# A change to a kernel

A Trainium2 kernel in Tile. Each change is traced through the code before it is run; then its result is given, and at the end why.

## The inputs

From the reference program:

~~~python
D_MODEL = 1024
BATCH = 1
SEQ = 256
DEPTH = 2
N_A = DEPTH // 2
N_B = DEPTH - N_A
LRU_WIDTH = D_MODEL
LRU_HEADS = 8
LRU_BLOCK = LRU_WIDTH // LRU_HEADS
LRU_CONV = 4
LRU_C = 8.0
N_HEADS = 8
HEAD_DIM = D_MODEL // N_HEADS
Q_BLOCK = 128
D_FF = 3 * D_MODEL
FFN_CONV = 3
DN_ALPHA = (2 * DEPTH) ** 0.25
DN_BETA = (8 * DEPTH) ** -0.25
LN_EPS = 1e-5
GRID_W = 64
CTX_LEN = 256
A_GROUPS = 4
A_GROUP_DIM = 128
A_WIDTH = A_GROUPS * A_GROUP_DIM
B_WIDTH = 512
CONV_WIDTH = 31
CONV_PAD = (CONV_WIDTH - 1) // 2
AB_IN = A_WIDTH + 2 * B_WIDTH
AB_MIX = A_WIDTH + B_WIDTH
C_HEADS = 4
C_KV_HEADS = 2
C_GROUP = C_HEADS // C_KV_HEADS
C_HEAD_DIM = 128
C_WIDTH = C_HEADS * C_HEAD_DIM
C_KV_WIDTH = C_KV_HEADS * C_HEAD_DIM
D_HEADS = 4
D_NOPE = 128
D_ROPE = 64
D_V = 128
Q_LORA = 384
KV_LORA = 256
D_WIDTH = D_HEADS * D_V
CD_IN = C_WIDTH + 2 * C_KV_WIDTH + Q_LORA + KV_LORA + D_ROPE
CD_MIX = C_WIDTH + D_WIDTH
ROPE_THETA = 10000.0
N_GROUPS = 4
EXPERTS_PER_GROUP = 8
TOP_K = 2
def setup_inputs(seed=0):
    out = dict(first_inputs(seed))
    for name, value in second_inputs(seed + 1).items():
        if name != "x":
            out[name + "_2"] = value
    return out
def setup_inputs(seed=0):
    import zlib
    import numpy as np
    out = dict(_drawn_inputs(seed))
    spreads = {}
    factors = {'lru_b_in': 3.617,
     'lru_conv_b': 4.266,
     'lru_b_gates': 8.0,
     'lru_b_out': 6.014,
     'ffn_conv_b': 6.565,
     'ctx_2': 3.014,
     'norm_mix_g_2': 3.889,
     'conv_b_2': 7.22,
     'conv_norm_g_2': 5.1,
     'q_norm_g_2': 8.0,
     'k_norm_g_2': 8.0,
     'cq_norm_g_2': 8.0,
     'ckv_norm_g_2': 8.0,
     'router_grp_b_2': 8.0,
     'router_exp_b_2': 5.64}
    for name, (base, spread) in spreads.items():
        noise = np.random.default_rng([zlib.crc32(name.encode()), seed]).standard_normal(out[name].shape)
        drawn = base * np.exp(spread * noise) if base else spread * noise
        out[name] = __import__('jax').numpy.asarray(drawn.astype(out[name].dtype))
    for name, factor in factors.items():
        out[name] = (out[name] * factor).astype(out[name].dtype)
    return out
~~~

## The kernel

This version passes the check below. Parts that the changes do not touch are left out, as marked.

~~~python
import math
from contextlib import ExitStack
import numpy as np
import concourse.bass as bass
import concourse.tile as tile
from concourse import mybir
from concourse._compat import with_exitstack
F32 = mybir.dt.float32
F32R = mybir.dt.float32r
I32 = mybir.dt.int32
AF = mybir.ActivationFunctionType
ALU = mybir.AluOpType
AX = mybir.AxisListType
PSUM = bass.MemoryType.PSUM
P = 128
D = 1024
T = 256
# ... lines 18 to 134 left out
class _K:
    RING = 5
    SPLITS = 4
    def __init__(self, ctx, tc, a):
# ... lines 139 to 146 left out
        pool = lambda name, bufs, **kw: ctx.enter_context(tc.tile_pool(name=name, bufs=bufs, **kw))
        self.const = c = pool("const", 1)
        self.rings = [[pool("ring", self.RING), self.RING]]
        self.ps = pool("ps", 1, space=PSUM)
# ... lines 151 to 192 left out
    def enter(self, name, side=None):
        p = self.tc.tile_pool(name=name, bufs=1, side=side)
# ... lines 195 to 198 left out
    def enter_ring(self, n, side="right", free=None):
        name = f"ring{len(self.rings) + 1}"
        p = self.tc.tile_pool(name=name, bufs=n, side=side)
# ... lines 202 to 208 left out
    def tile(self, pool, shape, dt=F32, tag=None, bufs=1):
        return self.open[pool][1].tile(shape, dt, name=tag, tag=tag, bufs=bufs)
    def pt(self, tag="mm"):
        return self.ps.tile([P, 512], F32, name=tag, tag=tag, bufs={"mm": 3, "acc": 4, "mod": 1}[tag])
# ... lines 213 to 330 left out
        mm = self.nc.tensor.matmul
# ... lines 332 to 340 left out
    def tap(self, eng, out, src, w, new, act=False):
        nc = self.nc
        if eng is nc.vector:
            eng.scalar_tensor_tensor(out, src, w, out, op0=ALU.mult, op1=ALU.add)
            return
        t = new()[:, :src.shape[1]]
        if act:
            nc.scalar.activation(t, src, AF.Copy, scale=w)
        else:
            eng.tensor_scalar(t, src, w, 0.0, op0=ALU.mult, op1=ALU.add)
        eng.tensor_tensor(out, out, t, op=ALU.add)
# ... lines 352 to 377 left out
        ps = self.pt()[:, :w.shape[1]]
# ... lines 379 to 389 left out
        at = lambda a, k: a[k // 4][:, k % 4] if isinstance(a, list) else a[:, k]
# ... lines 391 to 440 left out
    def __init__(self, K, src, n, eps, tag="mm"):
        self.K, self.src, self.n, self.eps, self.tag = K, src, n, eps, tag
# ... lines 443 to 462 left out
        ps = self.st[:, o:o + 2 * m].rearrange("p (t j) -> p t j", j=m)
# ... lines 464 to 473 left out
        self.K.nc.tensor.matmul(r, lhsT=self.K.ones, rhs=self.d.rearrange("p t j -> p (t j)"), start=True, stop=True)
        return r
class _TwoNorms(_Rms):
    def __init__(self, K, i):
        super().__init__(K, K.x, KC, LN_EPS, "acc")
# ... lines 479 to 504 left out
        self.K.nc.tensor.matmul(bb, lhsT=self.K.ones, rhs=self.b2[:, 0:1], start=True, stop=True)
# ... lines 506 to 518 left out
class _Box:
    def __init__(self, K, pool):
        self._K, self._pool, self._t = K, pool, {}
    def new(self, name, shape, dt=F32, tag=None, bufs=1):
        self._t[name] = self._K.tile(self._pool, shape, dt, tag or name, bufs)
        return self._t[name]
    def __getattr__(self, name):
        return self._t[name]
def _block_out(K, B, name, oh, ol, bias=None):
# ... lines 528 to 531 left out
    def one(ci):
        def fn(h, wh, wl):
            m = 2 * ci + h
            ps = K.pt("acc")[:, :T]
# ... lines 536 to 542 left out
def _residual(K, B, ps, m, bias=None):
# ... lines 544 to 546 left out
        nc.vector.scalar_tensor_tensor(x, x, DN_ALPHA, ps, op0=ALU.mult, op1=ALU.add)
# ... lines 548 to 553 left out
    K.nc.tensor.matmul(B.sy, lhsT=K.ones, rhs=K.x[:, m], start=m == 0, stop=m == KC - 1)
def _lru(K, X):
    nc = K.nc
    K.add(lambda: K.enter("mix"))
    B = _Box(K, "mix")
# ... lines 559 to 581 left out
    def signal(ci):
        def fn(h, wh, wl):
# ... lines 584 to 586 left out
            pj = B.new("pj", [P, T], bufs=3)
            nc.scalar.activation(pj, ps, AF.Identity, bias=K.v("lru_b_in", 8 + j))
            eng = nc.gpsimd if h else nc.vector
            eng.tensor_scalar(B.xb[:, j], pj, K.v("lru_conv_w", 24 + j), K.v("lru_conv_b", j),
                              op0=ALU.mult, op1=ALU.add)
            for s in (1, 2, 3):
                K.tap(eng, B.xb[:, j, s:], pj[:, :T - s], K.v("lru_conv_w", (3 - s) * 8 + j),
                      lambda: B.new("tap", [P, T], bufs=2))
# ... lines 595 to 693 left out
def _ffn(K, l, X):
    nc = K.nc
    K.add(lambda: K.enter("ffn"))
    B = _Box(K, "ffn")
    def up(f):
        def fn(h, wh, wl):
# ... lines 700 to 709 left out
            hv = B.new(f"hv{f}", [P, 2, T], tag="hv", bufs=3)
# ... lines 711 to 729 left out
    def cut(f):
        g, k = f // 8, f % 8
        if k == 0:
            B.new(f"gh{g}", [P, 8, T], F32R, tag="gh", bufs=2)
            B.new(f"gl{g}", [P, 8, T], F32R, tag="gl", bufs=2)
# ... lines 735 to 737 left out
    def down(g, ci):
        def fn(h, wh, wl):
            if g == 0 and h == 0:
                B._t[f"acc{ci}"] = K.pt("acc")
            if g == 2 and h == 0 and ci == 0:
                X._t["sy"] = K.pt()[:, :T]
            ps = B._t[f"acc{ci}"][:, h * T:(h + 1) * T]
# ... lines 745 to 751 left out
            if g == 2 and h == 1:
                for i in range(2):
                    _residual(K, X, B._t[f"acc{ci}"][:, i * T:(i + 1) * T], 2 * ci + i)
# ... lines 755 to 765 left out
def _stick(K, X):
    nc = K.nc
    mm = nc.tensor.matmul
    K.add(lambda: K.enter("mix"))
    B = _Box(K, "mix")
# ... lines 771 to 781 left out
    def values(ci):
        def fn(h, wh, wl):
            if h == 0:
                B._t["pv"] = [K.pt("acc")[:, :256], K.pt("acc")[:, :256]]
# ... lines 786 to 792 left out
    def score(h):
        def fn():
# ... lines 795 to 799 left out
            u = B.new(f"u{h}", [P, W], tag="u", bufs=3)
            b = B.new(f"b{h}", [P, W], tag="b", bufs=8)
# ... lines 802 to 820 left out
    def output(h):
        def fn():
# ... lines 823 to 826 left out
            o = K.pt("acc")[:, :T]
# ... lines 828 to 895 left out
                nc.tensor.matmul(K.pm[32 * j:32 * j + 32], lhsT=K.sc[:, k], rhs=w[:, j * 512:(j + 1) * 512],
                                 start=k == 0, stop=k == KC - 1, skip_group_check=True, tile_position=(0, 32 * j))
            if k == KC - 1:
                s = K.tile("sm", [P, 512], F32, "sq", 2)
                nc.scalar.activation(s, K.pm, AF.Copy)
                t = K.pt("mod")
                for b in range(4):
                    nc.tensor.transpose(t[:, b * P:b * P + P], s[:, b * P:b * P + P], K.ident)
                tv = t.rearrange("p (b j s) -> p j b s", b=4, j=4)
                o = slice(g * 16, g * 16 + 16)
                for r in range(2):
                    nc.vector.tensor_tensor(K.mod[l][:, r, o].rearrange("p (j b) -> p j b", j=4), tv[:, :, :, r],
                                            K.v("mod_b_2", l * 48 + g * 16, 16).rearrange("p (j b) -> p j b", j=4),
                                            op=ALU.add)
        return fn
    for g in range(3):
        for k in range(KC):
            K.addw("mod_w_2", (l * 3 + g) * 8 + k, one(g, k), "raw", to)
def _modulate(K, src, l, r, which, gain, pool, parts=None, out=None, tmp=None, rms=None):
    nc = K.nc
    summed = rms is not None
    rms = rms or _Rms(K, src, KC, RMS_EPS)
    box = {}
    b = lambda k: K.mod[l][:, r, which * 8 + k:which * 8 + k + 1]
    def first():
        s = box["s"] = K.tile(pool, [P, 8], F32, "msc")
        nc.vector.scalar_tensor_tensor(s, K.mod[l][:, r, (which + 1) * 8:(which + 2) * 8], 1.0, gain,
                                       op0=ALU.add, op1=ALU.mult)
        if summed:
            rms.root(WARM[0])
            return
        rms.square(0)
        rms.square(1)
    def second():
        rms.add(0)
        rms.square(2)
        rms.add(1)
        rms.square(3)
    def third():
        rms.add(2)
        rms.add(3)
        rms.root()
    def scale(k0):
        def fn():
            if k0 == 0:
                box["r"] = rms.row()
                if summed:
                    K.warm(WARM[1])
            ks = range(k0, k0 + 4)
            g = lambda k: box["s"][:, k:k + 1]
            new = tmp or (lambda k: K.tile(pool, [P, T], F32, "mt", 3))
            if parts is not None:
                K.affine(ks, src, g, box["r"], b, new, *parts())
                return
            for k in ks:
                t = new(k)
                nc.vector.scalar_tensor_tensor(t, src[:, k], g(k), box["r"], op0=ALU.mult, op1=ALU.mult)
                nc.scalar.activation(out(k), t, AF.Identity, bias=b(k))
        return fn
    return ([first] if summed else [first, second, third]) + [scale(0), scale(4)]
def _fourier(K, src, r, pool, to, conv, sums=None):
    nc = K.nc
    mm = nc.tensor.matmul
    B = _Box(K, pool)
    def begin():
        B.new("hh", [P, KC, T], F32R)
        B.new("hl", [P, KC, T], F32R)
        B.new("u", [P, 4, T + 30])
        B.new("cv", [P, 4, T])
        B._t["cg"] = B.new("cg", [P, 4, T]) if conv else B.cv
        B.new("fa", [P, 4, T])
        B.new("taps", [P, 124])
        nc.vector.tensor_scalar_mul(B.taps, K.v("conv_w_2", 0, 124), 0.5)
        nc.gpsimd.memset(B.u[:, :, 0:15], 0.0)
        nc.gpsimd.memset(B.u[:, :, T + 15:], 0.0)
    def tap(eng, out, j, k, first):
        def fn():
            w = B.taps[:, k * 4 + j:k * 4 + j + 1]
            win = B.u[:, j, k:k + T]
            if first:
# ... lines 976 to 982 stand in the diff
            ps = K.pt()[:, :T]
            K.lin(ps, wh, wl, B.hh, B.hl)
            if h == 0:
                B.new("sg", [P, T])
                nc.scalar.activation(B.sg, ps, AF.Tanh, scale=0.5)
            else:
                nc.vector.scalar_tensor_tensor(B.u[:, j, 15:15 + T], B.sg, 1.0, ps, op0=ALU.add, op1=ALU.mult)
                for k in range(31):
                    e = k >= conv
                    K.later[e].append(tap((nc.vector, nc.gpsimd)[e], B.cg if e else B.cv, j, k, k in (0, conv)))
        return fn
    def transform_in(ci):
        def fn(h, wh, wl):
            ps = K.pt()[:, :T]
            K.lin(ps, wh, wl, B.hh, B.hl)
            nc.scalar.activation(B.fa[:, 2 * ci + h], ps, AF.Copy)
        return fn
    def transform_rows(g):
        def fn():
            if g == 0:
                B.new("ch", [P, KC, T], F32R, tag="hh")
                B.new("cl", [P, KC, T], F32R, tag="hl")
            ps = K.pt()
            for t in range(2):
                mm(ps[:, t * 256:t * 256 + 256], lhsT=B.fa[:, g, t * P:t * P + P], rhs=K.dft[:, 0:256],
                   start=True, stop=True)
            B.new(f"ab{g}", [P, 2, 2, P], tag="ab", bufs=2)
            nc.scalar.activation(B._t[f"ab{g}"].rearrange("p t c j -> p (t c j)"), ps, AF.Copy)
# ... lines 1011 to 1017 stand in the diff
                    mm(ps, lhsT=ab[:, t, c], rhs=K.dft[:, 256 + c * 512 + t * 256:512 + c * 512 + t * 256],
                       start=t + c == 0, stop=t + c == 2)
            K.parts(B.ch[:, g], B.cl[:, g], ps)
        return fn
    rms = _Rms(K, lambda: B.cv, 4, RMS_EPS)
    done = _Rms(K, src, KC, RMS_EPS, "acc")
    def gather():
        for q in K.later:
            while q:
                q.pop(0)()
        for q in range(2):
            if conv:
                qs = slice(2 * q, 2 * q + 2)
                nc.vector.tensor_add(B.cv[:, qs], B.cv[:, qs], B.cg[:, qs])
            rms.square(q)
    def root():
        rms.add(0)
        rms.add(1)
        rms.root()
    def norm():
        rs = rms.row()
        for j in range(4):
            nc.vector.scalar_tensor_tensor(B.cv[:, j], B.cv[:, j], K.v("conv_norm_g_2", j), rs,
                                           op0=ALU.mult, op1=ALU.mult)
            nc.scalar.activation(B.cv[:, j], B.cv[:, j], AF.Silu)
            K.parts(B.ch[:, 4 + j], B.cl[:, 4 + j], B.cv[:, j])
    def out(part, ci):
        def fn(h, wh, wl):
            for i in range(2):
                m = 4 * ci + 2 * h + i
                c = slice(i * P, i * P + P)
                ps = K.pt()[:, :T]
                K.lin3(ps, lambda k: wh[:, k, c], lambda k: wl[:, k, c], lambda k: B.ch[:, 4 * part + k],
                       lambda k: B.cl[:, 4 * part + k], 4)
                nc.vector.scalar_tensor_tensor(src[:, m], ps, K.mod[0][:, r, 16 + m:17 + m], src[:, m],
                                               op0=ALU.mult, op1=ALU.add)
            if part == 1 and conv:
                q = 2 * ci + h
                done.square(q)
                if q > 0:
                    done.add(q - 1)
        return fn
    def drain(n=1):
        if to is None:
            K.drain(5 * n, 3 * n)
    def weights(*args, **kw):
        n = len(K.steps)
        K.addw(*args, to=to, **kw)
        if to is None:
            last = K.steps.pop()
            drain()
            K.fill()
            K.steps.append(last)
            drain()
    K.add(begin, to)
    def here():
        if to is None:
            K.fill()
    for fn in _modulate(K, src, 0, r, 0, K.v("norm_mix_g_2", 0, 8), pool, parts=lambda: (B.hh, B.hl), rms=sums):
        K.add(fn, to)
        here()
    for j in range(4):
        weights("w_in_ab_2", j, signal(j))
        here()
    for ci in range(2):
        weights("w_in_ab_2", 4 + ci, transform_in(ci))
        here()
    for g in range(5):
        if g < 4:
            K.add(transform_rows(g), to)
        if g > 0:
            K.add(transform_cols(g - 1), to)
        drain()
        here()
    for ci in range(2):
        weights("w_out_ab_2", ci, out(0, ci), kind=(4, 256))
        here()
    for fn in (gather, root, norm):
        K.add(fn, to)
        here()
# ... lines 1098 to 1100 left out
    if conv:
        K.add(lambda: done.add(KC // 2 - 1))
    return done
def _attention(K, sums):
    nc = K.nc
    mm = nc.tensor.matmul
    O = _Box(K, "mx")
    B = _Box(K, "my")
# ... lines 1109 to 1114 left out
        K.rope = B.new("rope", [P, P + 4 * T])
# ... lines 1116 to 1124 left out
        ps = K.pt()[:, :o.stop - o.start]
# ... lines 1126 to 1132 left out
    def rope(out, src, t):
        ps = K.pt("acc")[:, :T]
        mm(ps, lhsT=K.rope[:, :P], rhs=src, start=True, stop=True)
        s = B.new("rs", [P, T], bufs=2)
# ... lines 1137 to 1147 left out
    def queries(h):
        def fn(_, wh, wl):
# ... lines 1150 to 1153 left out
            q = B.new("qg", [P, T], bufs=2)
# ... lines 1155 to 1179 left out
    def keys(h):
        def fn(_, wh, wl):
# ... lines 1182 to 1185 left out
            k = B.new("qg", [P, T], bufs=2)
# ... lines 1187 to 1210 left out
    def spread(j):
        return K.diagonal(B.ky[:, 4 * j:4 * j + 4], B.new("dk", [P, 4, P], bufs=2))
    def row():
        ps = K.pt()
        mm(ps, lhsT=K.ones, rhs=B.ds.pop(0).rearrange("p t j -> p (t j)"), start=True, stop=True)
# ... lines 1216 to 1227 left out
    def rope_key(_, wh, wl):
        ps = project(wh, wl, slice(0, N))
        B.new("kr", [P, N])
        k = B.new("qg", [P, T], bufs=2)
# ... lines 1232 to 1234 left out
    def values(h, wh, wl):
        if h == 0:
            B._t["pv"] = [K.pt("acc")[:, :256] for _ in range(4)]
# ... lines 1238 to 1245 left out
        ps = K.pt()[:, :T]
# ... lines 1247 to 1254 left out
    def rope_q(h, wh, wl):
        if h == 0:
            B.new("qr", [P, 2, T])
        q = B.new("qg", [P, T], bufs=2)
# ... lines 1259 to 1278 left out
    def score(i):
        def fn():
# ... lines 1281 to 1285 left out
            if h < 4:
                B.z.append(K.pt("acc"))
                mm(B.z[0], lhsT=B.qT[:, h, o], rhs=B.kT[:, h // 2], start=True, stop=True)
            elif h % 2 == 0:
                for j in range(2):
                    B.z.append(K.pt("acc"))
# ... lines 1292 to 1297 left out
            s = B.new("s3", [P, 3], bufs=4)
# ... lines 1299 to 1327 left out
    def out(ci):
        def fn(h, wh, wl):
            if h == 0:
                B._t[f"po{ci}"] = K.pt("acc")
# ... lines 1332 to 1406 left out
class _Moe:
    def __init__(self, K, l, srcs):
        self.K, self.l, self.srcs = K, l, srcs
# ... lines 1410 to 1415 left out
        K = self.K
# ... lines 1417 to 1422 left out
    def tokens(self, i, pool, tags, to=None, keep=False, rms=None, then=None, spare=None):
        K, l = self.K, self.l
# ... lines 1425 to 1446 left out
        def flip(t):
            def fn():
                h, lo = self.h2[2 * i + t]
                for n in range(2):
                    ps = K.pt("mm" if t + n == 2 else "acc")
# ... lines 1452 to 1474 left out
    def experts(self, i, rms=None, side=None, tail=None):
        K, l, srcs, NT = self.K, self.l, self.srcs, self.NT
        nc = K.nc
        mm = nc.tensor.matmul
        N = NT * P
        B = _Box(K, "moe")
# ... lines 1481 to 1542 left out
        def places():
            v = nc.vector
            ps = R._t["ps"] = K.pt("acc")
# ... lines 1546 to 1607 left out
        def lot(hs, i, xk, ws):
            gu = K.pt("acc")
# ... lines 1610 to 1639 left out
        at = lambda c: slice(c * CAP, c * CAP + CAP)
# ... lines 1641 to 1656 left out
        def give(ps, d, share=False):
            for i, (src, r) in enumerate(srcs):
                if share and i < len(srcs) - 1:
                    K.tap(nc.gpsimd, src[:, d], ps[:, i * T:(i + 1) * T], K.mod[l][:, r, 40 + d:41 + d],
# ... lines 1661 to 1664 left out
        def combine(half, yh, yl, PT):
            n = 512 // N
            for i in range(4 // n):
                ps = K.pt("acc" if i == 3 else "mm")
# ... lines 1669 to 1690 left out
        def more_gate_up(Pm, wt, ws, parts):
# ... lines 1692 to 1704 left out
            gu = K.pt("acc")
# ... lines 1706 to 1717 left out
        def more_project(parts, ws):
            hT, PT, wsl = parts
            ps = K.pt("acc")[:2 * LOT]
# ... lines 1721 to 1750 left out
        def second_begins(p):
            def fn(*ws):
                gu = B._t["gu"] = K.pt("acc")
# ... lines 1754 to 1758 left out
        def second(p):
            def fn(*ws):
# ... lines 1761 to 1770 left out
                PT, wsl = B._t["slots"] = B.new("PT", [P, N], F32R), B.new("wsl", [P, 1], bufs=2)
# ... lines 1772 to 1776 left out
        def down_begins(p, turns):
            def fn(*ws):
# ... lines 1779 to 1781 left out
                B._t["ys"] = [K.pt("acc"), K.pt("acc")]
# ... lines 1783 to 1797 left out
        def last():
# ... lines 1799 to 1809 left out
            ps = [pair(j, slice(N - T, N), "acc") for j in range(4)]
# ... lines 1811 to 1824 left out
            if len(srcs) > 1:
                ps.append(pair(3, slice(0, T), "acc"))
            src, r = srcs[0]
            for j, p in enumerate(ps):
                for i in range(2):
                    d = 2 * j + i
                    K.tap(nc.gpsimd, src[:, d], p[:, i * T:i * T + T], K.mod[l][:, r, 40 + d:41 + d], more_new, act=True)
# ... lines 1832 to 1898 left out
    K = _K(ctx, tc, a)
# ... lines 1900 to 1923 left out
        K.enter_ring(2, free=1)
        K.SPLITS = 3
        later.enter()
        K.enter("wp", "right")
        K.hold_lows = True
# ... lines 1929 to 1952 left out
~~~

## The check

Each version is built for the chip and then run in the instruction-level simulator with its race detector on. The run must end, and the outputs must be finite and agree with the reference within bounds. A version can fail by a data race, a semaphore race, a deadlock, NaN or inf, wrong values, a read of memory that it has not written, or a refusal by the build. The simulator fills memory that was never written with NaN and refuses most reads of bytes that still belong to an earlier tile. Tile gives a tile its slot at its first write; tiles of one tag take their slots in the order in which the code first writes them, while other ready work may be reordered; a deadlock over slots is found when the kernel is built.

## Change 1, to the kernel above

~~~diff
--- before.py
+++ after.py
@@ -976,7 +976,7 @@
                 bias = K.v("conv_b_2", j) if k == 0 else 0.0
                 eng.tensor_scalar(out[:, j], win, w, bias, op0=ALU.mult, op1=ALU.add)
             else:
-                K.tap(eng, out[:, j], win, w, lambda: B.new("tap", [P, T], bufs=2), act=conv > 0)
+                K.tap(eng, out[:, j], win, w, lambda: B.new("tap", [P, T], bufs=5 if conv else 2), act=conv > 0)
         return fn
     def signal(j):
         def fn(h, wh, wl):
@@ -1011,7 +1011,7 @@
         return fn
     def transform_cols(g):
         def fn():
-            ps = K.pt()[:, :T]
+            ps = K.pt("acc" if conv else "mm")[:, :T]
             ab = B._t[f"ab{g}"]
             for t in range(2):
                 for c in range(2):
~~~

### Trace

1. Hunk one, in `_fourier.tap`: the scratch tile "tap" (pool `pool`, shape [P, T] fp32) goes from `bufs=2` to `bufs=5 if conv else 2`. Hunk two, in `transform_cols`: `K.pt()[:, :T]` becomes `K.pt("acc" if conv else "mm")[:, :T]`, so four PSUM tiles (g = 0..3) move from tag "mm" (3 banks) to tag "acc" (4 banks) when `conv` is nonzero.

2. Space for hunk one. Each tap tile is 256 × 4 = 1024 bytes per partition. Three more slots add 3 KiB in the call that has `conv` nonzero. Among the other tiles of that box: "hh" and "hl" 8 KiB each, "u" 4 × 286 × 4 = 4576 bytes, "cv", "cg" and "fa" 4 KiB each. The sizes of rings, constants and the enclosing pools are left out, so the total cannot be formed; growth is small.

3. Is `bufs` consistent within one pool and tag? `B.new("tap", ...)` reaches `self.open[pool][1].tile(shape, dt, name=tag, tag=tag, bufs=bufs)`. Within one `_fourier` call `conv` is a constant, so every request states the same number. A second `_fourier` call with `conv == 0` would state 2; whether it shares a pool instance is not printed. `_lru` uses "tap" with `bufs=2` in its own "mix" entry. No printed line mixes 5 and 2 in one open pool.

4. Who uses the tap tile? In `K.tap`, `eng is nc.vector` returns before `new()`. Only gpsimd calls it, for e = 1, k > conv. `t = new()[:, :src.shape[1]]` has width T = 256; ScalarE writes all of it with `AF.Copy, scale=w`, and GpSimd reads all of it in `tensor_tensor(out, out, t)`. With five slots, taps 1 to 5 take fresh slots and tap 6 takes the first again after its one reader. Each tile is written before its read, and releases follow from that reader. The sum into `cg[:, j]` stays one chain on the same operands in the same order.

5. PSUM capacity. The pool has mm 3, acc 4, mod 1: 8 tiles of 512 fp32, 2 KiB each, so all eight banks. "acc" keeps `bufs=4` through the dictionary in `pt`; no ninth bank is asked for.

6. Can the four new "acc" tiles block on slots? Tile g is written by four matmuls, `start=t + c == 0`, `stop=t + c == 2`, and read by `K.parts(B.ch[:, g], B.cl[:, g], ps)`, after which it is free. It needs no other acc tile to finish. A block needs an older acc tile in the same call that stays live across `transform_cols` and whose last reader comes later in order.

7. Which acc tiles live across it? `done = _Rms(K, src, KC, RMS_EPS, "acc")` has tag "acc". Its first use is `done.square(q)` in `out(1, ci)` under `part == 1 and conv`, after the transforms, and after `out(0, ci)`, gather, root and norm. So at g = 0..3 `done` has no tile. The `rms` of `cv` has the default tag "mm". `sums`, passed as `rms=sums`, may hold an acc tile (`_TwoNorms` passes "acc"), but its row is read by `scale(0)` and `scale(4)` in `_modulate`, added before the signal steps. It is finished before g = 0.

8. Does other work interleave with acc tiles? With `to is None`, `K.drain(5 * n, 3 * n)` pops taps, which use no PSUM, and `K.fill()` runs other queued steps, whose call lines are left out. The printed modulation step `to` uses `K.pm` and `K.pt("mod")`. If a filled step held up to three acc tiles, one slot would still serve the four in turn; holding all four is not shown. The second stream, steps added with `to` set, is presumably the `conv == 0` call and then keeps "mm"; its call line is left out.

9. Accumulation bits: the first matmul of each group has `start=True`, and each tile owns a whole bank, so the Trainium skill's point that `first_mm` clears the 2 KiB bank's bits harms no neighbouring group. Is `stop` odd at t + c == 2? Only t = c = 1 gives 2, the fourth matmul, and `t + c == 0` is only the first.

10. Operands for hunk two: the slice [P, 256] fp32 has the same shape, memory and readers as before. `K.parts` receives PSUM either way, so engine legality does not change.

11. Weighing: values are unchanged; only slot counts and bank choice move. The riskiest access is the "acc" tile at g = 0..3 beside `sums` and `done`; the order of `K.add(transform_cols(g - 1), to)` before `out(1, ci)`, with each tile consumed by `K.parts`, closes it. Residual risk is the unseen SBUF total and the filled steps. Forecast: it passes.

Verdict before the run: it passes the check (chance of passing: 83 in 100).

### Result

The version passed the check. It also gave the right result on a Trainium2 chip.

## Why change 1 passed

A near version deadlocked:

~~~text
DeadlockException: Deadlock detected!
Tile acc_7746 (needed by I-7747, InstMatmult from kernel.py::1018) is waiting for a slot of tag 'acc' (without tag= or offset=, a tile's tag is its name) of pool 'ps' (bufs=4); all of that tag's slots are held by acc_6725, acc_6784, acc_6843, acc_6902.
Tile ffn_w_down1_7757 (needed by I-7758, InstDMACopy from kernel.py::258) is waiting for a slot of tag 'w' of pool 'ring' (bufs=5); all of that tag's slots are held by ffn_w_down1_7610, ffn_w_down1_7680, ffn_w_up1_7398, ffn_w_up1_7468, ffn_w_up1_7538.
If the tiles on a line above must be live at the same time, raise bufs= for their tag or give some of them another tag.
[cut]
~~~

From that version to this one:

~~~diff
--- before.py
+++ after.py
@@ -1012,5 +1012,5 @@
     def transform_cols(g):
         def fn():
-            ps = K.pt("acc")[:, :T]
+            ps = K.pt("acc" if conv else "mm")[:, :T]
             ab = B._t[f"ab{g}"]
             for t in range(2):
~~~

`transform_cols` is shared by calls with `conv` nonzero and `conv == 0`. The `conv == 0` call must not take an "acc" bank, and `K.pt("acc" if conv else "mm")` keeps it on "mm".

The near version differs only by `K.pt("acc")`. Its message names an acc tile needed by a matmul, with all four slots held by acc_6725, acc_6784, acc_6843 and acc_6902. The same block has ffn_w_down1_7757 waiting for a ring slot. The holders are likely the FFN accumulators: `down` makes `B._t[f"acc{ci}"] = K.pt("acc")` at `g == 0 and h == 0`. It reads them in `_residual` only at `g == 2 and h == 1`, with `2 * ci + i` covering eight columns, so ci runs 0 to 3 and all four banks stay live through the down projection. The transform step then waits for a bank that, if so, only later `down` steps free; that those steps stand behind it is inferred from the ring line, where loaded `ffn_w_down1` tiles still hold slots.

Since the conditional alone cures it, the blocked call is one with `conv == 0`; that it is interleaved with the FFN through `to` is likely, its call line being left out. In the `conv` call the four tiles follow one another, each consumed by `K.parts`. The deciding rule, that a tile must get its slot from an earlier holder when all of its tag's slots are held, comes from the message.

The trace in hindsight. Right outcome. Steps 6 to 8 decided it, but the protecting branch was only touched: step 8 says the `conv == 0` call "then keeps "mm"" without naming what would hold "acc".

Step 8 stops at "holding all four is not shown" without looking at the printed `down`. The printed `down` makes one "acc" tile for each ci at g == 0 and reads it at g == 2. With `2 * ci + i` over eight columns that is ci 0 to 3: four tiles, all of the tag. Whether `down` is among the steps filled beside the `conv` call is not printed.

Step 6 is false in "A block needs an older acc tile in the same call". The pool `ps` and its tag "acc" serve the whole kernel, so tiles of any step queued among the call's steps can hold the slots, as the FFN accumulators likely did in the near version.

Step 8 guessed which call is queued with `to`; step 7 guessed that `sums` holds an acc tile. The pass settles for the simulator and the build the open doubts on the SBUF total and on filled steps beside the `conv` call; the chip run gave the right result.

To carry over. When a shared step moves to another PSUM tag, check each caller's interleaving: list which long-lived tiles hold every slot of that tag (here `down`'s four "acc" tiles) while that step may be queued among their users.
